# A change to a kernel

A Trainium2 kernel in raw Bass. Each change is traced through the code before it is run; then its result is given, and at the end why.

## The inputs

From the reference program:

~~~python
D_MODEL = 1024
BATCH = 1
SEQ = 512
DEPTH = 1
CHUNK = 64
Q_BLOCK = 128
MEM_LEN = 256
SB_HEADS = 8
SB_HEAD_DIM = 64
SB_W = SB_HEADS * SB_HEAD_DIM
RET_HEADS = 8
RET_QK_DIM = 64
RET_V_DIM = 128
RET_QK_W = RET_HEADS * RET_QK_DIM
RET_V_W = RET_HEADS * RET_V_DIM
ROPE_BASE = 10000.0
IN_SPLITS = (SB_W, SB_W, SB_W, RET_QK_W, RET_QK_W, RET_V_W, RET_V_W, D_MODEL, D_MODEL)
IN_W = sum(IN_SPLITS)
X_HEADS = 4
X_HEAD_DIM = D_MODEL // X_HEADS
N_EXPERTS = 32
TOP_K = 4
D_FF = D_MODEL
SWIGLU_LIMIT = 7.0
SWIGLU_ALPHA = 1.702
EXPERT_BLOCK = 128
NORM_EPS = 1e-5
kernel_name = "hybrid_stickbreak_retention_xattn_moe"
_drawn_inputs = setup_inputs
def setup_inputs(seed: int = 0) -> dict:
    key = jax.random.key(seed)
    ks = jax.random.split(key, 20)
    f32 = jnp.float32
    def w(k, shape, fan_in):
        return jax.random.normal(k, shape, f32) * fan_in ** -0.5
    def gain(k, shape):
        return 1.0 + 0.02 * jax.random.normal(k, shape, f32)
    L = DEPTH
    return {
        "x": jax.random.normal(ks[0], (BATCH, SEQ, D_MODEL), f32),
        "mem": jax.random.normal(ks[1], (BATCH, MEM_LEN, D_MODEL), f32),
        "g_mix": gain(ks[2], (L, D_MODEL)),
        "w_in": w(ks[3], (L, D_MODEL, IN_W), D_MODEL),
        "w_sb_o": w(ks[4], (L, SB_W, D_MODEL), SB_W),
        "w_ret_o": w(ks[5], (L, RET_V_W, D_MODEL), RET_V_W),
        "w_mix_out": w(ks[6], (L, D_MODEL, D_MODEL), D_MODEL),
        "g_xattn": gain(ks[7], (L, D_MODEL)),
        "g_mem": gain(ks[8], (L, D_MODEL)),
        "w_cq": w(ks[9], (L, D_MODEL, D_MODEL), D_MODEL),
        "w_ckv": w(ks[10], (L, D_MODEL, 2 * D_MODEL), D_MODEL),
        "w_co": w(ks[11], (L, D_MODEL, D_MODEL), D_MODEL),
        "g_moe": gain(ks[12], (L, D_MODEL)),
        "w_router": w(ks[13], (L, D_MODEL, N_EXPERTS), D_MODEL),
        "b_router": 0.01 * jax.random.normal(ks[14], (L, N_EXPERTS), f32),
        "w_exp_in": w(ks[15], (L, N_EXPERTS, D_MODEL, 2 * D_FF), D_MODEL),
        "b_exp_in": 0.01 * jax.random.normal(ks[16], (L, N_EXPERTS, 2 * D_FF), f32),
        "w_exp_out": w(ks[17], (L, N_EXPERTS, D_FF, D_MODEL), D_FF),
        "b_exp_out": 0.01 * jax.random.normal(ks[18], (L, N_EXPERTS, D_MODEL), f32),
        "g_final": gain(ks[19], (D_MODEL,)),
    }
def setup_inputs(seed=0):
    import zlib
    import numpy as np
    out = dict(_drawn_inputs(seed))
    spreads = {}
    factors = {'g_xattn': 3.022,
     'g_mem': 4.384,
     'b_exp_in': 37.054,
     'b_exp_out': 42.805,
     'g_final': 8.027,
     'g_moe': 5.034,
     'b_router': 7.202}
    for name, (base, spread) in spreads.items():
        noise = np.random.default_rng([zlib.crc32(name.encode()), seed]).standard_normal(out[name].shape)
        drawn = base * np.exp(spread * noise) if base else spread * noise
        out[name] = __import__('jax').numpy.asarray(drawn.astype(out[name].dtype))
    for name, factor in factors.items():
        out[name] = (out[name] * factor).astype(out[name].dtype)
    return out
~~~

## The kernel

This version passes the check below. Parts that the changes do not touch are left out, as marked.

~~~python
from contextlib import ExitStack
import numpy as np
import concourse.bass as bass
from concourse import mybir
ALU = mybir.AluOpType
ACT = mybir.ActivationFunctionType
F32 = mybir.dt.float32
F32R = mybir.dt.float32r
BF16 = mybir.dt.bfloat16
U32 = mybir.dt.uint32
AX = mybir.AxisListType
P = 128
T = 512
TT = T // P
D = 1024
KT = D // P
M = 256
MT = M // P
HEADS = 8
# ... lines 20 to 27 left out
BC = 3 * D // 2
# ... lines 29 to 40 left out
PC = CH // 2
SPL = 6
AHEAD = 5
ROWS = 8
W1 = KT
# ... lines 46 to 52 stand in the diff
         ("rg0", "N", 2, 4, 512, "act"), ("rg1", "N", 2, 4, 512, "act"),
         ("gs0", "T", 2, 4, T, "act"), ("gs1", "T", 2, 4, T, "act"),
         ("gr0", "T", 2, 4, T, "act"), ("gr1", "T", 2, 4, T, "act"),
         ("so0", "T", 1, 4, T, "dve"), ("ro0", "T", 2, 4, T, "dve"),
         ("so1", "T", 1, 4, T, "dve"), ("ro1", "T", 2, 4, T, "dve"),
# ... lines 58 to 66 left out
class Slab:
    def __init__(self, spec, chunk0, tile0, prev):
        self.name, self.kind, self.chunks, self.tiles, self.cols, self.owner = spec
        self.chunk0 = chunk0
        self.tile0 = tile0
        self.out0 = prev.get(self.owner, 0)
def lay_slabs():
    slabs, chunk, tile, outs = {}, 0, 0, {"act": 0, "dve": 0}
# ... lines 75 to 83 left out
        slabs[s.name] = s
# ... lines 85 to 108 left out
def layer_kernel(nc, x, mem, g_mix, w_in, w_sb_o, w_ret_o, w_mix_out, g_xattn, g_mem, w_cq, w_ckv, w_co,
                 g_moe, w_router, b_router, w_exp_in, b_exp_in, w_exp_out, b_exp_out, g_final,
                 c_mats, c_rot, c_dec, c_tok, out):
    slabs, DENSE, outs_total = lay_slabs()
# ... lines 113 to 118 left out
    with ExitStack() as ctx:
# ... lines 120 to 128 left out
        work = sb("work", [P, 15360])
        ps = ctx.enter_context(nc.psum_tensor("ps", [P, 8, 512], F32))
        op2 = early("op2", [P, 4096], F32R)
        raw = early("raw", [P, RAW, CH])
        wh = early("wh", [P, SPL, PC], F32R)
        wl = early("wl", [P, SPL, PC], F32R)
# ... lines 135 to 142 left out
        bias_f = sb("bias_f", [P, 2 * D + D])
        bias_b = sb("bias_b", [P, 2 * D + D], BF16)
# ... lines 145 to 154 left out
        cur = small[:, 84:92].rearrange("p (t o) -> p t o", t=TT)
        def w_(a, n):
            return work[:, a:a + n]
        def view(a, tiles, n):
            return w_(a, tiles * n).rearrange("p (t n) -> p t n", t=tiles)
# ... lines 160 to 174 stand in the diff
        q_x, k_x, v_x = view(0, KT, T), view(4096, KT, M), view(6144, MT, D)
        mem_nat = view(12288, MT, D)
        prob = view(12288, 4, M)
        prob_t = view(13312, 2, MT * T)
        neg_from_r, neg_ones_r = (op2[:, 1536 + P * n:1536 + P * n + P] for n in range(2))
        def soft_parts(h, kb):
            n = T - P * kb
            if h % 2 == 0:
                return acts[:, OFF[kb]:OFF[kb] + n], acts[:, 1280 + OFF[kb]:1280 + OFF[kb] + n]
            low = {0: acts[:, 2560:3072], 1: op2[:, 3584:3968], 2: bias[:, 1280:1536], 3: bsel[:, :]}[kb]
            return bias[:, OFF[kb]:OFF[kb] + n], low
        h_nat = view(0, TT, D)
        h_t = view(4096, 4, T)
        g_moe_b = w_(7168, D)
        mats2 = view(12288, 4, P)
        before, ones, iota, exp_rows = (mats2[:, n, :] for n in range(4))
        logit = view(12800, TT, NE)
        before_b, ones_b = (w_(15104 + 64 * n, 64).bitcast(BF16) for n in range(2))
        sel_b = w_(15232, 64).bitcast(BF16).rearrange("p (t e) -> p t e", t=TT)
        g_moe_c = small[:, 0:8]
        logit_t = work[:, 6656:7168]
        square = w_(0, 4096).rearrange("p (t n) -> p t n", t=8)
# ... lines 197 to 248 left out
        op_h = oph[:, :].rearrange("p (t n) -> p t n", t=KT)
        op_l = opl[:, :].rearrange("p (t n) -> p t n", t=KT)
        op2_h = op2[:, 0:2048].rearrange("p (t n) -> p t n", t=4)
        op2_l = op2[:, 2048:4096].rearrange("p (t n) -> p t n", t=4)
# ... lines 253 to 258 left out
        w_hi, w_lo, w_used = sem("w_hi"), sem("w_lo"), sem("w_used")
        in_x = [sem(f"in_x{t}") for t in range(TT)]
        in_mats, in_cols, in_rot, in_mem, in_res = (
            sem(n) for n in ("in_mats", "in_cols", "in_rot", "in_mem", "in_res"))
# ... lines 263 to 266 left out
        tile_done = sem("tile_done")
        tile_out = {"act": sem("tile_out_act"), "dve": sem("tile_out_dve")}
        tr_done, op_hi, op_lo = sem("tr_done"), sem("op_hi"), sem("op_lo")
        z_done, soft_raw, soft_done, zc_done, wexp_done, wts_done, o_done, o_hi, o_lo = (
            sem(n) for n in ("z_done", "soft_raw", "soft_done", "zc_done", "wexp_done", "wts_done", "o_done", "o_hi", "o_lo"))
        ln_done, neg_ready, soft_hi, soft_lo = (sem(n) for n in ("ln_done", "neg_ready", "soft_hi", "soft_lo"))
        rot_done, rot_out = sem("rot_done"), sem("rot_out")
# ... lines 274 to 294 left out
        def dense_source(g):
# ... lines 296 to 298 left out
            half, name = g - s.chunk0, s.name
            order = list(slabs)
            if order.index(name) < 13:
                src, col = w_in[0], order.index(name)
# ... lines 303 to 306 left out
            return src[half * 512:(half + 1) * 512, col * 512:(col + 1) * 512].rearrange("(a p) n -> p a n", p=P)
# ... lines 308 to 315 left out
        class Chain:
            def __init__(self, eng, s):
                self.eng, self.s, self.n = eng, s, 0
            def __call__(self, ins):
                ins.then_inc(self.s, 1)
# ... lines 321 to 354 stand in the diff
                if hd >= 1:
                    pe.wait_ge(op_lo, 5 * KT + 2 * (hd - 1) + dt + 1)
                for m in range(MT):
                    a = hd * XD + dt * P
                    ins = nc.tensor.matmul(ps[:, 6 + dt, :], v_x[:, m, a:a + P],
# ... lines 360 to 363 left out
        def _(sp):
            for t in range(TT):
                sp.dma_start(x_nat[:, t, :], x[0, t * P:(t + 1) * P, :]).then_inc(in_x[t], 16)
            for g in range(DENSE):
                if g >= RAW:
                    sp.wait_ge(w_lo, 2 * (g - RAW + 1))
# ... lines 370 to 373 left out
            for c in range(EC):
                if c == 0:
                    sp.wait_ge(w_used, 2 * (slabs["mv1"].chunk0 + slabs["mv1"].chunks))
                elif 2 <= c < 6:
                    sp.wait_ge(w_lo, 2 * (DENSE - RAW + c - 1))
                elif c == 6:
                    sp.wait_ge(w_used, DP)
# ... lines 381 to 383 left out
            def refill(p, now, after=None):
                for c in range(EC):
                    if c < W1 and after is None:
                        continue
                    sp.wait_ge(w_used, p * EC + (DP + c - 3))
# ... lines 389 to 391 left out
            for c in range(W1):
                sp.wait_ge(w_used, DP + c + 1)
# ... lines 394 to 404 left out
            with sp.If(n > 0):
                with sp.Fori(0, OVER) as j:
                    with sp.If(j < n):
                        b = sp.value_load(table[0:1, bass.ds(j, 1)], min_val=0, max_val=OB - 1)
                        sp.wait_ge(w_used, j * EC + (DP + NE * EC))
# ... lines 410 to 420 left out
        def _(pool):
            pool.dma_start(ident, c_mats[0]).then_inc(in_mats, 16)
            for dst, src, done in ((gmix_c, g_mix, in_gmix), (gxat_c, g_xattn, in_cols), (gmem_c, g_mem, in_cols)):
                with nc.allow_non_contiguous_dma(reason="a gain for each channel"):
                    pool.dma_start(dst, src[0].rearrange("(k p) -> p k", p=P)).then_inc(done, 16)
# ... lines 426 to 445 stand in the diff
                    pool.wait_ge(rot_out, 8)
                if h >= 2:
                    pool.wait_ge(sc_out, 4 * (h - 1))
                pool.dma_start(decay[:, h % 2, :], c_dec[h]).then_inc(in_dec[h % 2], 16)
            pool.wait_ge(tr_done, TR_RET)
# ... lines 451 to 460 left out
            for r in range(3):
                rows = slice(32 * r, 32 * r + 32)
                pool.dma_start(bias_f[rows, 0:2 * D], b_exp_in[0]).then_inc(in_bias, 16)
                pool.dma_start(bias_f[rows, 2 * D:3 * D], b_exp_out[0]).then_inc(in_bias, 16)
            pool.wait_ge(in_bias, 96)
            nc.gpsimd.tensor_scalar(bias_f[0:96, D:2 * D], bias_f[0:96, D:2 * D], 1.0, None, ALU.add).then_inc(b_one, 1)
# ... lines 467 to 476 left out
            def bias_of(dst, e):
                nc.gpsimd.tensor_copy(dst, exp_rows[0:96, bass.ds(e, 1)].to_broadcast([96, 32])).then_inc(sel_ready, 1)
# ... lines 479 to 549 left out
        def _(act):
            chain = Chain(act, act_chain)
            def split(g):
                slot = g % SPL
                c = g // 2
                if g % 2 == 0:
                    act.wait_ge(w_landed[c % RAW], 16 * (c // RAW + 1))
                if g >= SPL:
                    act.wait_ge(w_used, g - SPL + 1)
                nc.scalar.activation(wh[:, slot, :], raw[:, c % RAW, g % 2 * PC:(g % 2 + 1) * PC], ACT.Copy).then_inc(w_hi, 1)
            def take(name, f, meanwhile={}):
                s = slabs[name]
                for c in range(2 * s.chunks):
                    if 2 * s.chunk0 + c + AHEAD < DP:
                        split(2 * s.chunk0 + c + AHEAD)
                    if c in meanwhile:
                        meanwhile[c]()
                if s.owner != "act":
                    return
                for t in range(s.tiles):
                    if t < s.tiles - 1:
                        act.wait_ge(tile_done, s.tile0 + t + 1)
                    else:
                        act.wait_ge(w_used, 2 * (s.chunk0 + s.chunks))
                    f(t).then_inc(tile_out["act"], 1)
# ... lines 575 to 582 left out
            def operand_hi(dst, n0, tiles, cols, gain=None, first_tr=0, first=0):
                for k in range(first, tiles):
                    act.wait_ge(tr_done, first_tr + k + 1)
                    src = ps[:, 4 + k % 4, 0:cols]
                    nc.scalar.activation(dst[:, k, :], src, ACT.Copy,
# ... lines 588 to 600 left out
            split(0)
            act.wait_ge(in_gmix, 16)
            operand_hi(op_h, 0, KT, T, gmix_c, 0)
            for g in range(1, AHEAD):
                split(g)
            def copy(dst, scale=1.0):
                def f(t):
                    return nc.scalar.activation(dst[:, t, :], ps[:, t, 0:dst.shape[2]], ACT.Copy, scale=scale)
# ... lines 609 to 644 stand in the diff
                    return nc.scalar.activation(v_r[:, t, n * 512:(n + 1) * 512], ps[:, t, :], ACT.Copy)
                take(f"rv{n}", into)
            for n in range(2):
                def into(t, n=n):
                    return nc.scalar.activation(y_r[:, t, n * 512:(n + 1) * 512], ps[:, t, :], ACT.Silu)
                take(f"rg{n}", into)
            act.preload_act_table_set("sqrt_and_others")
            for h in range(HEADS):
# ... lines 653 to 656 left out
                for t in range(TT):
                    act.wait_ge(ro_out, 4 * h + t + 1)
                    yv = y_r[:, t, h * P:(h + 1) * P]
                    nc.scalar.activation(yv, yv, ACT.Copy, scale=rs[:, t:t + 1]).then_inc(y_done, 1)
            for n in range(2):
                def into(t, n=n):
                    return nc.scalar.activation(m_sb[:, 4 * n + t, :], ps[:, t, :], ACT.Sigmoid)
                take(f"gs{n}", into)
# ... lines 665 to 678 left out
            act.wait_ge(w_used, 2 * slabs["ro1"].chunk0 + 4)
            for k in range(KT):
                act.wait_ge(tile_out["dve"], (slabs["ro0"].out0 if k < 4 else slabs["ro1"].out0 - 4) + k + 1)
                nc.scalar.activation(op_h[:, k, :], m_sb[:, k, :], ACT.Copy).then_inc(op_hi, 1)
            take("mo0", None)
            take("mo1", None)
            act.wait_ge(tile_out["dve"], MIXED)
# ... lines 686 to 708 left out
            for part in range(3):
                if part:
                    act.wait_ge(b_lo, part)
                nc.scalar.activation(bias_b[0:96 - 32 * part, :], bias_f[0:96 - 32 * part, :], ACT.Copy).then_inc(b_hi, 1)
            act.preload_act_table_set("sqrt_and_others")
            def squares(half):
                acc = (ss, ss_more)[half]
                for t in range(TT):
                    act.wait_ge(tile_out["dve"], slabs[f"co{half}"].out0 + t + 1)
                    nc.scalar.activation(square[:, 4 * half + t, :], res[:, t, half * 512:(half + 1) * 512], ACT.Square,
                                         accum_out=acc[:, t:t + 1]).then_inc(n_sq, 1)
            def router_tile(k):
# ... lines 721 to 723 left out
                nc.scalar.activation(h_t[:, k % 4, :], ps[:, ROUTER_BANK[k], :], ACT.Copy).then_inc(ht_out, 1)
# ... lines 725 to 741 left out
            nc.scalar.activation(logit_t, ps[:, 4, :], ACT.Copy).then_inc(lgt_out, 1)
# ... lines 743 to 751 left out
            def x_keep(n, g):
                act.wait_ge(xt_made, n + 1)
                nc.scalar.activation(x_t(g).rearrange("p (b k) n -> p b k n", b=2),
                                     ps[:, 6:8, 0:4 * CAP].rearrange("p b (k n) -> p b k n", k=4)[:, :, :, 0:32 * g], ACT.Copy).then_inc(xt_kept, 1)
# ... lines 756 to 765 left out
            def y_keep(n, g, dst, tiles, c, down_end, first=False):
                act.wait_ge(w_used, down_end)
                if not first:
                    act.wait_ge(y_stored, n * 64)
                if g > 2:
                    nc.scalar.activation(y_sb[:, 2, :], ps[:, 5, 0:256], ACT.Copy).then_inc(y_third, 1)
                nc.scalar.activation(y_sb[:, 0:2, :], ps[:, 4, :].rearrange("p (j n) -> p j n", j=2), ACT.Copy).then_inc(y_kept, 1)
# ... lines 773 to 810 left out
            with act.If(n > 0):
                act.wait_ge(zero_ready, 1)
                act.dma_start(y_over.rearrange("(c p) d -> p c d", p=CAP),
                              xrows.unsqueeze(1).to_broadcast([CAP, NC - NE, D])).then_inc(zero_stored, 16)
# ... lines 815 to 822 left out
            for t in range(TT):
# ... lines 824 to 828 left out
                if t < TT - 1:
# ... lines 830 to 832 left out
                    nc.scalar.activation(o_sb[:, t % 2, :], res[:, t, :], ACT.Copy, scale=rstd[:, t:t + 1]).then_inc(o_scaled, 1)
        @block.vector
        def _(dve):
            chain = Chain(dve, dve_chain)
            def split(g):
                dve.wait_ge(w_hi, g + 1)
                slot = g % SPL
                nc.vector.tensor_tensor(wl[:, slot, :], raw[:, g // 2 % RAW, g % 2 * PC:(g % 2 + 1) * PC], wh[:, slot, :], ALU.subtract).then_inc(w_lo, 1)
            def take(name, f, meanwhile={}):
                s = slabs[name]
                for c in range(2 * s.chunks):
                    if 2 * s.chunk0 + c + AHEAD < DP:
                        split(2 * s.chunk0 + c + AHEAD)
                    if c in meanwhile:
                        meanwhile[c]()
                if s.owner != "dve":
                    return
                for t in range(s.tiles):
                    if t < s.tiles - 1:
                        dve.wait_ge(tile_done, s.tile0 + t + 1)
                    else:
                        dve.wait_ge(w_used, 2 * (s.chunk0 + s.chunks))
                    f(t).then_inc(tile_out["dve"], 1)
            def norm_scale(xv, dst, tiles, acc, rs, sq_n, inv_n):
# ... lines 857 to 861 left out
                for t in range(tiles):
                    nc.vector.tensor_scalar(dst[:, t, :], xv[:, t, :], rs[:, t:t + 1], None, ALU.mult).then_inc(n_xs, 1)
            def operand_lo(dst, hi, n0, tiles, cols, gain=None, first=0):
                for k in range(first, tiles):
                    dve.wait_ge(op_hi, n0 + k + 1)
                    src = ps[:, 4 + k % 4, 0:cols]
                    if gain is None:
                        ins = nc.vector.tensor_tensor(dst[:, k, :], src, hi[:, k, :], ALU.subtract)
                    else:
                        ins = nc.vector.scalar_tensor_tensor(dst[:, k, :], src, gain[:, k:k + 1], hi[:, k, :],
                                                             ALU.mult, ALU.subtract)
                    ins.then_inc(op_lo, 1)
            for t in range(TT):
                dve.wait_ge(n_sq, t + 1)
                chain(nc.vector.tensor_scalar(rstd[:, t:t + 1], ss[:, t:t + 1], 1.0 / D, EPS, ALU.mult, ALU.add))
                chain.wait()
                nc.vector.reciprocal(rstd[:, t:t + 1], rstd[:, t:t + 1]).then_inc(n_inv, 1)
                dve.wait_ge(n_sqrt, t + 1)
                nc.vector.tensor_scalar(x_nat[:, t, :], x_nat[:, t, :], rstd[:, t:t + 1], None, ALU.mult).then_inc(n_xs, 1)
            split(0)
# ... lines 882 to 915 stand in the diff
                v = (q_r, k_r)[u // 4][:, u % 4, :]
                dve.wait_ge(rot_done, u + 1)
                if u >= 2:
                    dve.wait_ge(rot_out, u - 1)
                chain(nc.vector.tensor_tensor(rot_tmp[:, u % 2, :], ps[:, 4 + u % 4, :], sine, ALU.mult))
                chain(nc.vector.tensor_tensor(v, v, cosine, ALU.mult))
                chain.wait()
                nc.vector.tensor_tensor(v, v, rot_tmp[:, u % 2, :], ALU.add).then_inc(rot_out, 1)
            for name in ("rv0", "rv1", "rg0"):
                take(name, None)
            def decayed(h):
# ... lines 927 to 929 left out
                for kb in range(4):
# ... lines 931 to 933 left out
                    ins = nc.vector.tensor_tensor(scores[:, h % 2, OFFA[kb]:OFFA[kb] + near], ps[:, 4 + kb, 0:near],
                                                  decay[:, h % 2, 0:near], ALU.mult)
                    for b in range(2, n // P):
                        ins = nc.vector.scalar_tensor_tensor(
                            scores[:, h % 2, OFFA[kb] + b * P:OFFA[kb] + b * P + P], ps[:, 4 + kb, b * P:b * P + P],
                            float(np.exp(LOG_DECAY[h] * P * (b - 1))), decay[:, h % 2, P:2 * P], ALU.mult, ALU.mult)
                    ins.then_inc(sc_out, 1)
            def normed(g):
# ... lines 942 to 956 left out
                for t in range(TT):
                    yv = y_r[:, t, g * P:(g + 1) * P]
                    nc.vector.scalar_tensor_tensor(yv, bank[:, t, :], mv[:, 0, t:t + 1], yv,
                                                   ALU.subtract, ALU.mult).then_inc(ro_out, 1)
# ... lines 961 to 963 left out
            dve.wait_ge(tile_out["act"], slabs["rg1"].out0 + 4)
# ... lines 965 to 971 left out
            dve.wait_ge(tile_out["act"], GATED)
# ... lines 973 to 991 left out
            for k in range(KT):
                dve.wait_ge(op_hi, 3 * KT + k + 1)
                nc.vector.tensor_tensor(op_l[:, k, :], m_sb[:, k, :], op_h[:, k, :], ALU.subtract).then_inc(op_lo, 1)
# ... lines 995 to 1006 left out
            for u in range(XH * TT + 2):
# ... lines 1008 to 1020 left out
                if u >= 2:
# ... lines 1022 to 1026 left out
                    dst = prob_t[:, hd % 2, :].rearrange("p (m n) -> p m n", m=MT)[:, :, t * P:(t + 1) * P]
                    nc.vector.tensor_copy(dst, ps[:, 4 + v % 2, 0:M].rearrange("p (m n) -> p m n", m=MT)).then_inc(xt_out, 1)
# ... lines 1029 to 1031 left out
            for n in range(2):
# ... lines 1033 to 1036 left out
                if n == 0:
                    for part in range(2):
                        rows = slice(0, 64 - 32 * part)
                        dve.wait_ge(b_hi, part + 1)
                        nc.vector.tensor_tensor(bias_f[rows, :], bias_f[rows, :], bias_b[rows, :], ALU.subtract).then_inc(b_lo, 1)
# ... lines 1042 to 1089 left out
            def index(n, g):
                dve.wait_ge(idx_done, n + 1)
                nc.vector.tensor_copy(idx[0:32 * g, :], ps[0:32 * g, 3, 0:1]).then_inc(idx_out, 1)
# ... lines 1093 to 1190 left out
            def swiglu(n, g, up_end, first=False):
                dve.wait_ge(w_used, up_end)
# ... lines 1193 to 1221 left out
            with dve.If(n > 0):
# ... lines 1223 to 1229 left out
                for u in range(TT * TOPK):
# ... lines 1231 to 1233 left out
                    nc.vector.scalar_tensor_tensor(res[:, u // TOPK, :], y_rows[:, u % ROWS, :], g2[:, u:u + 1],
                                                   res[:, u // TOPK, :], ALU.mult, ALU.add).then_inc(over_used, 1)
                dve.wait_ge(over_used, TT * TOPK)
            for t in range(TT):
                for k in range(TOPK):
# ... lines 1239 to 1242 left out
                    nc.vector.scalar_tensor_tensor(res[:, t, :], y_rows[:, u % ROWS, :], gate[:, t, k:k + 1], res[:, t, :],
                                                   ALU.mult, ALU.add).then_inc(row_used, 1)
# ... lines 1245 to 1255 left out
        def _(pe):
            def three(o, a_hi_, a_lo_, b_hi_, b_lo_, start, stop):
                nc.tensor.matmul(o, a_hi_, b_hi_, start=start, stop=False)
                nc.tensor.matmul(o, a_hi_, b_lo_, start=False, stop=False)
                return nc.tensor.matmul(o, a_lo_, b_hi_, start=False, stop=stop)
            def project(name, oh_, ol_, ready=None, meanwhile={}, free={}):
                s = slabs[name]
                for c in range(2 * s.chunks):
                    g = 2 * s.chunk0 + c
                    pe.wait_ge(w_lo, g + 1)
                    w_h, w_l = (v[:, g % SPL, :].rearrange("p (a n) -> p a n", a=2) for v in (wh, wl))
                    for t in range(s.tiles):
                        if c == 0 and s.bank_free[t]:
                            owner, count = s.bank_free[t]
                            pe.wait_ge(tile_out[owner], count)
                        if c == 0 and t in free:
                            pe.wait_ge(*free[t])
                        for a in range(2):
                            k = 2 * c + a
                            if ready and t == 0:
                                pe.wait_ge(ready[0], ready[1] + k + 1)
                            first, last = k == 0, k == 4 * s.chunks - 1
                            o = ps[:, t, 0:s.cols]
                            cut = slice(t * P, (t + 1) * P)
                            if s.kind == "T":
                                ins = three(o, w_h[:, a, cut], w_l[:, a, cut], oh_[:, k, :], ol_[:, k, :], first, last)
                            else:
                                ins = three(o, oh_[:, k, cut], ol_[:, k, cut], w_h[:, a, :], w_l[:, a, :], first, last)
                        if t == s.tiles - 1:
                            ins.then_inc(w_used, 1)
                        elif c == 2 * s.chunks - 1:
                            ins.then_inc(tile_done, 1)
                    if c in meanwhile:
                        meanwhile[c]()
# ... lines 1290 to 1298 left out
                pe.wait_ge(n_xs, t + 1)
                for k in range(4):
                    ins = nc.tensor.transpose(ps[:, 4 + k, t * P:(t + 1) * P], x_nat[:, t, k * P:(k + 1) * P], ident)
                    if t == TT - 1:
                        ins.then_inc(tr_done, 1)
# ... lines 1304 to 1344 stand in the diff
                project(name, op_h, op_l)
            def retention_scores(h):
                r = 64 * (h % 2)
                for kb in range(4):
                    n = T - P * kb
                    if h >= 1:
                        pe.wait_ge(sc_out, 4 * (h - 1) + kb + 1)
                    nc.tensor.matmul(ps[:, 4 + kb, 0:n], k_r[r:r + 64, h // 2, kb * P:(kb + 1) * P],
                                     q_r[r:r + 64, h // 2, kb * P:T], start=True, stop=True).then_inc(sc_done, 1)
            pe.wait_ge(rot_out, 8)
            retention_scores(0)
            project("rg1", op_h, op_l)
            for h in range(1, HEADS + 1):
                if h < HEADS:
                    retention_scores(h)
                if h >= 1:
                    g = h - 1
                    pe.wait_ge(sc_out, 4 * (g + 1))
                    if g < 2:
                        pe.wait_ge(tile_out["act"], slabs["rg1"].out0 + g + 1)
# ... lines 1365 to 1373 left out
            pe.wait_ge(y_done, 4 * HEADS)
# ... lines 1375 to 1393 left out
            pe.wait_ge(tile_out["act"], outs_total["act"])
# ... lines 1395 to 1414 left out
            def router_transposes(half):
                for t in range(TT):
                    pe.wait_ge(tile_out["dve"], slabs[f"co{half}"].out0 + t + 1)
# ... lines 1418 to 1421 left out
            def router_product(half):
# ... lines 1423 to 1431 left out
                ins.then_inc((lg_half, lgt_done)[half], 1)
# ... lines 1433 to 1449 left out
            def index(n, g, first=False):
                pe.wait_ge(pick_ready, n + 1)
                if not first:
                    pe.wait_ge(idx_out, n)
                for t in range(TT):
                    for c in range(2):
                        ins = nc.tensor.matmul(ps[0:32 * g, 3, 0:1], pick[:, t, 0:32 * g], tok_b[:, t, c:c + 1],
                                               start=(t == 0 and c == 0), stop=(t == TT - 1 and c == 1))
                ins.then_inc(idx_done, 1)
# ... lines 1459 to 1475 left out
            def up(n, g, sel, first=False):
# ... lines 1477 to 1481 left out
                for j in range(g):
                    for s in range(4):
                        ins = nc.tensor.matmul(ps[32 * s:32 * s + 32, j, :], sel_now, b_in[:, s, :, :], start=True, stop=False,
                                               tile_position=(0, 32 * s), skip_group_check=True)
# ... lines 1486 to 1488 left out
                for k in range(KT):
# ... lines 1490 to 1495 left out
                    ins.then_inc(w_used, 1)
            def y_bank(s, j):
                return ps[32 * s:32 * s + 32, 4 + j // 2, j % 2 * 256:j % 2 * 256 + 256]
            def down(n, g, sel, first=False):
# ... lines 1500 to 1503 left out
                for j in range(g):
                    for s in range(4):
                        ins = nc.tensor.matmul(y_bank(s, j), sel_old, b_out[:, s, :], start=(j % 2 == 0), stop=False,
                                               tile_position=(0, 32 * s), skip_group_check=True)
                ins.then_inc(sel_used, 1)
                at = act_t(g)
                for q in range(W2):
                    pe.wait_ge(w_ring[W1 + q], n * 16 + 16)
                    w = ring[:, W1 + q, :].rearrange("p (a s n) -> p a s n", a=2, s=4)
                    for a in range(2):
                        for j in range(g):
                            for s in range(4):
                                ins = nc.tensor.matmul(y_bank(s, j), at[:, a, j, q, :], w[:, a, s, :], start=False,
                                                       stop=(q == W2 - 1 and a == 1), tile_position=(0, 32 * s),
                                                       skip_group_check=True)
                    ins.then_inc(w_used, 1)
# ... lines 1520 to 1533 left out
            def step(p, i, to_turn=True, to_index=True):
# ... lines 1535 to 1537 left out
                if to_index:
                    index(p + 2, CYCLE[(i + 2) % 3])
# ... lines 1540 to 1549 left out
            n = pe.value_load(n_over, min_val=0, max_val=OVER)
            with pe.If(n > 0):
                with pe.Fori(0, OVER) as j:
                    with pe.If(j < n):
                        index(j + NE, GR)
                        x_turn(j + NE)
# ... lines 1556 to 1561 stand in the diff
TR_RET = 2 * KT
_S, _N, _O = lay_slabs()
MIXED = _S["mo1"].out0 + 4
GATED = _S["gr1"].out0 + 4
_INS = ["x", "mem", "g_mix", "w_in", "w_sb_o", "w_ret_o", "w_mix_out", "g_xattn", "g_mem", "w_cq", "w_ckv", "w_co",
        "g_moe", "w_router", "b_router", "w_exp_in", "b_exp_in", "w_exp_out", "b_exp_out", "g_final"]
def kernel(**inputs):
# ... lines 1569 to 1574 left out
    for name, a in given.items():
        arrays[f"in_{name}"] = a
        args.append(nc.dram_tensor(f"in_{name}", a.shape, mybir.dt.from_np(a.dtype), kind="ExternalInput").ap())
    args.append(nc.dram_tensor("out_rows", (1, T, D), F32, kind="ExternalOutput").ap())
# ... lines 1579 to 1581 left out
~~~

## The check

Each version is built for the chip and then run in the instruction-level simulator with its race detector on. The run must end, and the outputs must be finite and agree with the reference within bounds. A version can fail by a data race, a semaphore race, a deadlock, NaN or inf, wrong values, a read of memory that it has not written, or a refusal by the build. The simulator fills memory that was never written with NaN and refuses most reads of bytes that still belong to an earlier tile.

## Change 1, to the kernel above

~~~diff
--- before.py
+++ after.py
@@ -46,7 +46,9 @@
 W2 = KT // 2
 EC = W1 + W2
 SILU_MAX = float(np.float32(ALPHA * LIMIT / (1.0 + np.exp(-ALPHA * LIMIT))))
-LAG = 3
+PAIRS = HEADS // 2
+UNITS = [(p, kb) for p in range(PAIRS) for kb in (3, 2, 1, 0)]
+RING = 3
 SLABS = [("sbq", "T", 2, 4, T, "act"), ("sbk", "T", 2, 4, T, "act"), ("sbv", "N", 2, 4, 512, "act"),
          ("rq", "T", 2, 4, T, "act"), ("rk", "T", 2, 4, T, "act"),
          ("rv0", "N", 2, 4, 512, "act"), ("rv1", "N", 2, 4, 512, "act"),
@@ -160,15 +162,14 @@
         neg_from, neg_ones, rot_swap = (w_(14976 + P * n, P) for n in range(3))
         x_nat = view(0, TT, D)
         q_sb, k_sb, v_sb = view(0, 4, T), view(2048, 4, T), view(4096, TT, 512)
-        abs_z = view(6144, 3, 512)
-        soft = view(7680, 2, 1280)
-        wts = view(10240, 2, 1280)
-        q_r, k_r, v_r = view(0, 4, T), view(2048, 4, T), view(4096, TT, D)
-        y_r = view(8192, TT, D)
-        cosine, sine = w_(12288, T), w_(12800, T)
-        rot_tmp = view(13312, 2, T)
-        decay = view(12288, 2, 2 * P)
-        scores = view(12800, 2, 1280)
+        soft = w_(6144, RING * 1024).rearrange("p (r h n) -> p r h n", r=RING, h=2)
+        wts = w_(9216, RING * 1024).rearrange("p (r h n) -> p r h n", r=RING, h=2)
+        q_r, k_r, v_r = view(12800, 4, T), view(2560, 4, T), view(4608, TT, D)
+        y_r = view(8704, TT, D)
+        cosine, sine = w_(0, T), w_(T, T)
+        rot_tmp = view(1024, 2, T)
+        decay = view(14848, 2, 2 * P)
+        scores = view(0, 2, 1280)
         m_sb, m_ret = view(0, KT, T), view(4096, KT, T)
         res = view(8192, TT, D)
         xs2 = view(0, TT, D)
@@ -321,34 +322,21 @@
                 self.n += 1
             def wait(self):
                 self.eng.wait_ge(self.s, self.n)
-        def head_out_act(act, h):
-            act.wait_ge(o_done, h + 1)
-            r = 64 * (h % 2)
-            nc.scalar.activation(op2_h[r:r + 64, h // 2, :], ps[r:r + 64, 6 + h % 2, :], ACT.Copy).then_inc(o_hi, 1)
+        def pair_out_act(act, p):
+            act.wait_ge(o_done, 4 * p + 4)
+            nc.scalar.activation(op2_h[:, p, :], ps[:, 6, :], ACT.Copy).then_inc(o_hi, 1)
         def cross_hi(act, hd):
             for dt in range(2):
                 act.wait_ge(xo_done, 2 * hd + dt + 1)
                 nc.scalar.activation(op_h[:, 2 * hd + dt, :], ps[:, 6 + dt, :], ACT.Copy).then_inc(op_hi, 1)
-        def head_out_dve(dve, h):
-            dve.wait_ge(o_hi, h + 1)
-            r = 64 * (h % 2)
-            nc.vector.tensor_tensor(op2_l[r:r + 64, h // 2, :], ps[r:r + 64, 6 + h % 2, :], op2_h[r:r + 64, h // 2, :],
-                                    ALU.subtract).then_inc(o_lo, 1)
+        def pair_out_dve(dve, p):
+            dve.wait_ge(o_hi, p + 1)
+            nc.vector.tensor_tensor(op2_l[:, p, :], ps[:, 6, :], op2_h[:, p, :], ALU.subtract).then_inc(o_lo, 1)
         def cross_lo(dve, hd):
             for dt in range(2):
                 k = 2 * hd + dt
                 dve.wait_ge(op_hi, 5 * KT + k + 1)
                 nc.vector.tensor_tensor(op_l[:, k, :], ps[:, 6 + dt, :], op_h[:, k, :], ALU.subtract).then_inc(op_lo, 1)
-        def head_out(pe, h):
-            pe.wait_ge(wts_done, 4 * h + 4)
-            if h >= 2:
-                pe.wait_ge(o_lo, h - 1)
-            for kb in range(4):
-                n = T - P * kb
-                ins = nc.tensor.matmul(ps[:, 6 + h % 2, kb * P:T], v_sb[:, kb, (h // 2) * P:(h // 2 + 1) * P],
-                                       wts[:, h % 2, OFF[kb]:OFF[kb] + n], start=(kb == 0), stop=(kb == 3),
-                                       skip_group_check=True)
-            ins.then_inc(o_done, 1)
         def cross_out(pe, hd):
             pe.wait_ge(xt_out, TT * (hd + 1))
             for dt in range(2):
@@ -426,20 +414,17 @@
             pool.dma_start(w_(14976, 3 * P).rearrange("p (c n) -> p c n", c=3),
                            c_mats[1:4].rearrange("c p n -> p c n")).then_inc(in_neg, 16)
             def keep_before(view_):
-                return nc.gpsimd.affine_select(out=view_, in_=view_, pattern=[[1, P]], compare_op=ALU.is_gt, fill=0.0,
+                return nc.gpsimd.affine_select(out=view_, in_=view_, pattern=[[0, 2], [1, P]], compare_op=ALU.is_gt, fill=0.0,
                                                base=0, channel_multiplier=-1)
-            units = [(h, kb) for h in range(HEADS) for kb in (3, 2, 1, 0)]
-            for step in range(len(units) + LAG):
-                if step < len(units):
-                    h, kb = units[step]
+            for step in range(len(UNITS) + 2):
+                if step >= 2:
+                    pool.wait_ge(wexp_done, step - 1)
+                    keep_before(wts[:, (step - 2) % RING, :, 0:P]).then_inc(wts_done, 1)
+                if step < len(UNITS):
                     pool.wait_ge(soft_raw, step + 1)
-                    keep_before(soft[:, h % 2, OFF[kb]:OFF[kb] + P]).then_inc(soft_done, 1)
-                if step >= LAG:
-                    h, kb = units[step - LAG]
-                    pool.wait_ge(wexp_done, step - LAG + 1)
-                    keep_before(wts[:, h % 2, OFF[kb]:OFF[kb] + P]).then_inc(wts_done, 1)
-            pool.wait_ge(o_done, HEADS)
-            pool.dma_start(w_(12288, 2 * T).rearrange("p (c n) -> p c n", c=2),
+                    keep_before(soft[:, step % RING, :, 0:P]).then_inc(soft_done, 1)
+            pool.wait_ge(o_done, len(UNITS))
+            pool.dma_start(w_(0, 2 * T).rearrange("p (c n) -> p c n", c=2),
                            c_rot.rearrange("c p n -> p c n")).then_inc(in_rot, 16)
             for h in range(HEADS):
                 if h == 0:
@@ -609,36 +594,45 @@
                 return f
             take("sbq", copy(q_sb, 64 ** -0.5))
             take("sbk", copy(k_sb))
-            take("sbv", copy(v_sb))
+            def fill_out(name, dst, t, nth):
+                sl = slabs[name]
+                if nth < 3:
+                    act.wait_ge(tile_done, sl.tile0 + nth + 1)
+                else:
+                    act.wait_ge(w_used, 2 * (sl.chunk0 + sl.chunks))
+                nc.scalar.activation(dst[:, t, :], ps[:, 7, :], ACT.Copy).then_inc(tile_out["act"], 1)
             act.preload_act_table_set("natural_log_exp_and_others")
-            units = [(h, kb) for h in range(HEADS) for kb in (3, 2, 1, 0)]
-            for step in range(len(units) + LAG):
-                if step < len(units):
-                    h, kb = units[step]
+            for step in range(len(UNITS) + 3):
+                if step < len(UNITS):
+                    p, kb = UNITS[step]
                     n = T - P * kb
-                    z = abs_z[:, step % 3, 0:n]
+                    z = soft[:, step % RING, :, 0:n]
                     act.wait_ge(z_done, step + 1)
-                    if step >= 3:
-                        act.wait_ge(soft_raw, step - 2)
-                    chain(nc.scalar.activation(z, ps[:, step % 6, 0:n], ACT.Abs))
+                    if step >= RING:
+                        act.wait_ge(soft_lo, step - RING + 1)
+                    b = 2 * (step % RING)
+                    chain(nc.scalar.activation(z, ps[:, b:b + 2, 0:n], ACT.Abs))
+                if 2 <= step < len(UNITS) + 2:
+                    u = step - 2
+                    n_u = T - P * UNITS[u][1]
+                    act.wait_ge(zc_done, u + 1)
+                    if u >= RING:
+                        act.wait_ge(o_done, u - RING + 1)
+                    b = 2 * (u % RING)
+                    nc.scalar.activation(wts[:, u % RING, :, 0:n_u], ps[:, b:b + 2, 0:n_u], ACT.Exp).then_inc(wexp_done, 1)
+                if step < len(UNITS):
                     chain.wait()
                     chain(nc.scalar.activation(z, z, ACT.Exp, scale=-1.0))
                     chain.wait()
                     nc.scalar.activation(z, z, ACT.Ln, bias=1.0).then_inc(ln_done, 1)
-                if step >= LAG:
-                    u = step - LAG
-                    h, kb = units[u]
-                    n = T - P * kb
-                    act.wait_ge(zc_done, u + 1)
-                    if h >= 2 and kb == 3:
-                        act.wait_ge(o_done, h - 1)
-                    nc.scalar.activation(wts[:, h % 2, OFF[kb]:OFF[kb] + n], ps[:, u % 6, 0:n],
-                                         ACT.Exp).then_inc(wexp_done, 1)
-                if step >= LAG + 5 and (step - LAG) % 4 == 1 and step < len(units):
-                    head_out_act(act, (step - LAG - 5) // 4)
-            head_out_act(act, HEADS - 2)
-            head_out_act(act, HEADS - 1)
-            take("rq", copy(q_r))
+                if step in V_DONE:
+                    fill_out("sbv", v_sb, 3 - V_DONE.index(step), V_DONE.index(step))
+                if step in R_DONE:
+                    fill_out("rq", q_r, R_DONE.index(step), R_DONE.index(step))
+                for g in range(*SPLIT_AT.get(step, (0, 0))):
+                    split(2 * slabs["sbv"].chunk0 + g)
+                if step >= 6 and step % 4 == 2:
+                    pair_out_act(act, step // 4 - 1)
             take("rk", copy(k_r))
             for n in range(2):
                 def into(t, n=n):
@@ -882,34 +876,35 @@
             operand_lo(op_l, op_h, 0, KT, T, gmix_c)
             for g in range(1, AHEAD):
                 split(g)
-            for name in ("sbq", "sbk", "sbv"):
+            for name in ("sbq", "sbk"):
                 take(name, None)
-            units = [(h, kb) for h in range(HEADS) for kb in (3, 2, 1, 0)]
             dve.wait_ge(in_neg, 16)
             nc.vector.tensor_copy(neg_from_r, neg_from).then_inc(neg_ready, 1)
             nc.vector.tensor_copy(neg_ones_r, neg_ones).then_inc(neg_ready, 1)
-            for step in range(len(units) + 1):
-                if step < len(units):
-                    h, kb = units[step]
+            for step in range(len(UNITS) + 3):
+                if step < len(UNITS):
+                    p, kb = UNITS[step]
                     n = T - P * kb
+                    b = 2 * (step % RING)
+                    z = soft[:, step % RING, :, 0:n]
                     dve.wait_ge(ln_done, step + 1)
-                    nc.vector.scalar_tensor_tensor(soft[:, h % 2, OFF[kb]:OFF[kb] + n], ps[:, step % 6, 0:n], 0.0,
-                                                   abs_z[:, step % 3, 0:n], ALU.max, ALU.add).then_inc(soft_raw, 1)
-                    u = step
-                    high, low = soft_parts(h, kb)
-                    whole = soft[:, h % 2, OFF[kb]:OFF[kb] + T - P * kb]
-                    dve.wait_ge(soft_done, u + 1)
-                    if h >= 2 and kb == 3:
-                        dve.wait_ge(zc_done, 4 * (h - 1))
-                    nc.vector.tensor_copy(high, whole).then_inc(soft_hi, 1)
-                    dve.wait_ge(soft_hi, u + 1)
-                    nc.vector.tensor_tensor(low, whole, high, ALU.subtract).then_inc(soft_lo, 1)
-                if step >= 10 and step % 4 == 2:
-                    head_out_dve(dve, step // 4 - 2)
-            dve.wait_ge(zc_done, len(units))
-            head_out_dve(dve, HEADS - 2)
-            head_out_dve(dve, HEADS - 1)
-            take("rq", None)
+                    nc.vector.scalar_tensor_tensor(z, ps[:, b:b + 2, 0:n], 0.0, z, ALU.max, ALU.add).then_inc(soft_raw, 1)
+                for g in range(*SPLIT_AT.get(step, (0, 0))):
+                    split(2 * slabs["sbv"].chunk0 + g)
+                if step < len(UNITS):
+                    dve.wait_ge(soft_done, step + 1)
+                    if p >= 1 and kb == 3:
+                        dve.wait_ge(zc_done, 4 * p)
+                    for hh in range(2):
+                        high, low = soft_parts(hh, kb)
+                        nc.vector.tensor_copy(high, z[:, hh, :]).then_inc(soft_hi, 1)
+                    dve.wait_ge(soft_hi, 2 * step + 2)
+                    for hh in range(2):
+                        high, low = soft_parts(hh, kb)
+                        ins = nc.vector.tensor_tensor(low, z[:, hh, :], high, ALU.subtract)
+                    ins.then_inc(soft_lo, 1)
+                if step >= 6 and step % 4 == 2:
+                    pair_out_dve(dve, step // 4 - 1)
             take("rk", None)
             dve.wait_ge(in_rot, 16)
             for u in range(8):
@@ -1304,41 +1299,84 @@
             transposes(x_nat, TT, 0, range(4, KT))
             project("sbq", op_h, op_l, (op_lo, 0))
             project("sbk", op_h, op_l)
-            project("sbv", op_h, op_l)
-            pe.wait_ge(neg_ready, 2)
-            units = [(h, kb) for h in range(HEADS) for kb in (3, 2, 1, 0)]
-            pe.wait_ge(tile_out["act"], 12)
-            for step in range(len(units) + LAG + 2):
-                if step < len(units):
-                    h, kb = units[step]
-                    n = T - P * kb
-                    r = 64 * (h % 2)
-                    if step >= 6:
-                        pe.wait_ge(wexp_done, step - 5)
-                    nc.tensor.matmul(ps[:, step % 6, 0:n], k_sb[r:r + 64, h // 2, kb * P:(kb + 1) * P],
-                                     q_sb[r:r + 64, h // 2, kb * P:T], start=True, stop=True).then_inc(z_done, 1)
-                if LAG <= step < len(units) + LAG:
-                    u = step - LAG
-                    h, kb = units[u]
-                    pe.wait_ge(soft_lo, u + 1)
+            def fill(name, nth, t, half):
+                sl = slabs[name]
+                if half == 0:
+                    pe.wait_ge(tile_out["act"], sl.out0 + nth)
+                for c in (2 * half, 2 * half + 1):
+                    g = 2 * sl.chunk0 + c
+                    if nth == 0:
+                        pe.wait_ge(w_lo, g + 1)
+                    w_h, w_l = (v[:, g % SPL, :].rearrange("p (a n) -> p a n", a=2) for v in (wh, wl))
+                    cut = slice(t * P, (t + 1) * P)
+                    for a in range(2):
+                        k = 2 * c + a
+                        if sl.kind == "T":
+                            ins = three(ps[:, 7, :], w_h[:, a, cut], w_l[:, a, cut], op_h[:, k, :], op_l[:, k, :], k == 0, k == KT - 1)
+                        else:
+                            ins = three(ps[:, 7, :], op_h[:, k, cut], op_l[:, k, cut], w_h[:, a, :], w_l[:, a, :], k == 0, k == KT - 1)
+                    if nth == 3:
+                        ins.then_inc(w_used, 1)
+                    elif c == 3:
+                        ins.then_inc(tile_done, 1)
+            def z_pair(u):
+                p, kb = UNITS[u]
+                n = T - P * kb
+                if u >= RING:
+                    pe.wait_ge(wexp_done, u - RING + 1)
+                for hh in range(2):
+                    r = 64 * hh
+                    ins = nc.tensor.matmul(ps[:, 2 * (u % RING) + hh, 0:n], k_sb[r:r + 64, p, kb * P:(kb + 1) * P],
+                                           q_sb[r:r + 64, p, kb * P:T], start=True, stop=True)
+                ins.then_inc(z_done, 1)
+            def less_soft(u):
+                p, kb = UNITS[u]
+                pe.wait_ge(soft_lo, u + 1)
+                for hh in range(2):
                     for b in range(3, kb - 1, -1):
                         n = T - P * b
-                        for part in soft_parts(h, b):
-                            ins = nc.tensor.matmul(ps[:, u % 6, P * (b - kb):P * (b - kb) + n],
+                        for part in soft_parts(hh, b):
+                            ins = nc.tensor.matmul(ps[:, 2 * (u % RING) + hh, P * (b - kb):P * (b - kb) + n],
                                                    neg_from_r if b == kb else neg_ones_r, part, start=False, stop=True,
                                                    skip_group_check=True)
-                    ins.then_inc(zc_done, 1)
-                if step >= LAG + 5 and (step - LAG) % 4 == 1:
-                    head_out(pe, (step - LAG - 5) // 4)
-            pe.wait_ge(wexp_done, len(units))
-            project("rq", op_h, op_l)
+                ins.then_inc(zc_done, 1)
+            def pair_out(u):
+                p, kb = UNITS[u]
+                n = T - P * kb
+                pe.wait_ge(wts_done, u + 1)
+                if p == 0:
+                    pe.wait_ge(tile_out["act"], slabs["sbv"].out0 + 4 - kb)
+                elif kb == 3:
+                    pe.wait_ge(o_lo, p)
+                for hh in range(2):
+                    a = p * P + 64 * hh
+                    ins = nc.tensor.matmul(ps[64 * hh:64 * hh + 64, 6, kb * P:T], v_sb[:, kb, a:a + 64], wts[:, u % RING, hh, 0:n],
+                                           start=(kb == 3), stop=(kb == 0), tile_position=(0, 64 * hh), skip_group_check=True)
+                ins.then_inc(o_done, 1)
+            fill("sbv", 0, 3, 0)
+            pe.wait_ge(neg_ready, 2)
+            pe.wait_ge(tile_out["act"], 8)
+            for step in range(len(UNITS) + 3):
+                if step < len(UNITS):
+                    z_pair(step)
+                if step in V_PIECES:
+                    nth, half = divmod(V_PIECES.index(step) + 1, 2)
+                    fill("sbv", nth, 3 - nth, half)
+                if step in R_PIECES:
+                    nth, half = divmod(R_PIECES.index(step), 2)
+                    fill("rq", nth, nth, half)
+                if 2 <= step < len(UNITS) + 2:
+                    less_soft(step - 2)
+                if step >= 3:
+                    pair_out(step - 3)
+            pe.wait_ge(wexp_done, len(UNITS))
             project("rk", op_h, op_l)
             pe.wait_ge(tile_out["act"], 20)
             for u in range(8):
                 if u >= 4:
                     pe.wait_ge(rot_out, u - 3)
                 elif u == 0:
-                    pe.wait_ge(o_lo, HEADS)
+                    pe.wait_ge(o_lo, PAIRS)
                 nc.tensor.matmul(ps[:, 4 + u % 4, :], rot_swap, (q_r, k_r)[u // 4][:, u % 4, :], start=True,
                                  stop=True).then_inc(rot_done, 1)
             for name in ("rv0", "rv1", "rg0"):
@@ -1556,6 +1594,11 @@
                         up(j + NE, GR, j * 2 + (2 * NE + 1))
                         act_turn(j + NE, GR, j + (NE + 1))
                         down(j + NE, GR, j * 2 + (2 * NE + 2))
+V_PIECES = (0, 1, 2, 3, 4, 5, 6)
+V_DONE = (0, 2, 4, 6)
+R_PIECES = (7, 8, 9, 11, 13, 16, 17, 18)
+R_DONE = (8, 11, 16, 18)
+SPLIT_AT = {1: (5, 6), 7: (6, 8), 10: (8, 9), 12: (9, 10), 18: (10, 13)}
 OFF = {3: 0, 2: 128, 1: 384, 0: 768}
 OFFA = {0: 0, 1: 512, 2: 896, 3: 1152}
 ROUTER_BANK = (4, 5, 6, 7, 5, 6, 7, 0)
~~~

### Trace

1. The hunks in order:
- LAG goes; PAIRS=4, UNITS (16 pairs of p and kb), RING=3 arrive.
- Work views move: soft 6144–9216, wts 9216–12288, k_r 2560–4608, v_r 4608–8704, y_r 8704–12800, q_r 12800–14848, cosine/sine 0–1024, rot_tmp 1024–2048, decay 14848–15360, scores 0–2560.
- Head outputs become pair outputs in bank 6 (o_done, o_hi, o_lo).
- Pool masks two heads per instruction and loads cosine at 0.
- ACT: paired Abs/Exp/Ln, fill_out from bank 7, splits from SPLIT_AT.
- DVE: paired softplus and high/low parts.
- PE: fill, z_pair, less_soft, pair_out.
- Step tables at the end.

2. Views: does a new tenant arrive before the old reader leaves? Cosine over q_sb follows `pool.wait_ge(o_done, len(UNITS))`, which PE posts after every z matmul. k_r covers k_sb and 512 columns of v_sb; its writer waits for the rk products, issued on PE after all of pair_out, and the Trainium skill's TensorE page says matmuls complete in program order. v_r and y_r cover soft and wts, both dead by then, since PE passed `soft_lo` 16 and `wts_done` 16. q_r is filled inside the loop; 12800–14848 meets neither wts (ends 12288) nor the matrices (from 14976).

3. Does decay destroy rot_swap at 15232–15360? decay[:,1] is 15104–15360, so it does. Pool waits `rot_out` 8 at h==0, before both loads, and rot_out follows rot_done. Closed. Scores over cosine and rot_tmp: retention_scores(0) waits rot_out 8, and DVE writes only after those products. m_sb over scores: ACT writes gs0 after waiting for ro_out of h=7, t=3, so PE has finished with scores. The mem_nat and res loads are in left-out lines; the `tr_done, TR_RET` wait is printed just before them.

4. PSUM ring. Unit u uses banks 2(u%3) and the next, so 0–5. z_pair(3) waits wexp_done 1, so bank pair 0 has been read by Exp. DVE reads z after ln_done, hence after Abs; less_soft waits soft_lo u+1, hence after DVE; Exp waits zc_done u+1. No two engines share a bank unordered.

5. Soft ring. Abs for unit 3 writes slot 0 after `soft_lo` 1. soft_lo sits on the second head's subtraction, the last reader, on a FIFO queue. soft_hi counts two a unit and the wait is 2*step+2: unit 0 needs 2, unit 15 needs 32. The high/low buffers carry over within a pair; unit 4 waits zc_done 4, when all reads of pair 0 are done. Wts slot: Exp for unit 3 waits o_done 1.

6. Circular waits, middle step s=8. PE: z_pair(8) needs wexp_done 6, unit 5, from ACT step 7. The rq fill needs w_lo 15 and 16. less_soft(6) needs soft_lo 7, DVE step 6. pair_out(5) needs wts_done 6, Pool step 7. ACT step 8 needs z_done 9, soft_lo 6, then zc_done 7 from PE step 8, o_done 4. Pool step 8 needs wexp_done 7, then soft_raw 9. DVE step 8 needs ln_done 9 and soft_done 9, and being kb==3 with p=2, zc_done 8: less_soft(7) at PE step 9. PE step 9 begins with wexp_done 7, ACT step 8, and soft_lo 8, DVE step 7. No cycle.

7. Fills. sbv nth 0 half 0 precedes the loop and waits tile_out 8. Half 1 is at step 0, tiles 1–3 at steps 1–6. PE step 1 waits tile_out 9, from ACT step 0, whose `tile_done` arrives in PE step 0. PE step 6: fill(3,1), less_soft(4), then pair_out(3) waits tile_out 12. ACT step 6 needs zc_done 5, already issued ahead of that wait, then w_used 12, also ahead. Its later pair_out_act(0) waits o_done 4, but after the fill_out. No cycle. rq: tile 1 starts at step 9 after tile_out 13 (ACT step 8); tile 2 at 13 after ACT 11; tile 3 at 17 after ACT 16; its end at 18 is met by ACT 18. Bank 7 is thus drained before each refill.

8. Splits. take("sbk") ends at half-chunk 4+3+5=12. SPLIT_AT with base 8 gives 13; 14, 15; 16; 17; 18, 19, 20, and take("rk") resumes at 16+0+5=21. None is skipped or doubled. Each waits w_used g-5: 13 needs 8 (sbk finished); 14 and 15 need 9, 10 from PE step 5; 16 and 17 need 11, 12 from PE step 6; 18 and 19 need 13, 14 from step 17; 20 needs 15 from step 18. The ring of six slots holds 8–13 while sbv repeats its four chunks, and w_used rises only at nth==3. DVE's step-7 split sits between soft_raw and the low parts and waits for ACT's end of step 7; ACT 7 needs zc_done 6, hence soft_lo 6 from DVE step 5. Closes.

9. Bank 6 accumulation: the first product is now kb=3 on columns 384–511 with start=True. Are columns 0–383 stale? The Trainium skill's PSUM page says first_mm clears the bits of the whole bank over the quadrants written, and a later matmul overwrites where the bit is clear. kb=2 overwrites 256–383 and adds on 384–511; kb=0 completes all. The two heads write partitions 0–63 and 64–127, separate quadrants. Pair p≥1 starts after o_lo p: DVE step 4p+2, PE unit 4p at step 4p+3, while o_done 4p comes at PE step 4p+2. Ordered and free of a cycle.

10. op2_h[:,3,:] is 1536–2047, over neg_from_r and neg_ones_r. It is written at ACT step 18 after o_done 16; the last less_soft was PE step 17. op2_l[:,3,:] covers the 3584–3968 low part, after o_hi 4. Both close.

11. Operands and after the loop: Pool touches SBUF only; pattern [[0,2],[1,P]] tests column minus partition for each head, as before. DVE has one PSUM input. The rk project waits wexp_done 16 for banks 0–3; rotations wait o_lo PAIRS=4 (bank 6) and tile_out 20 (bank 7). pair_out_act and pair_out_dve run at steps 6, 10, 14, 18, giving p=0..3.

12. Forecast: no fault appears in the printed lines. The riskiest access is PE's step-6 wait for the v tile, closed by issuing less_soft(4) and fill(3,1) before it; the residual risk lies in left-out users of the moved views. A pass is expected.

Verdict before the run: it passes the check (chance of passing: 82 in 100).

### Result

The version passed the check. It also gave the right result on a Trainium2 chip.

## Why change 1 passed

A near version failed with a data race:

~~~text
RaceCondition: Single-core race (core 0)
READ(work) without proper synchronization with prior op WRITE(work) that updates in_rot to 16, but this READ only waited on in_rot >= 0. The prior op is SDMA packets on SWDGE queue 0 (qPoolDynamic) engines 0,1,2,3,4,5,6,7,8,9,10,11,12,13,14,15 (#5 on engine 0).
Prior Instruction I-1072 :  PL DMACopy wait:S[o_done]>=16 out=[dt.float32@work_set+12288:[[15360, 128], [512, 2], [1, 512]]] in=[dt.float32@in_c_rot_set:[[512, 128], [65536, 2], [1, 512]]] queue=qPoolDynamic mode=Copy oob_is_err=True cce_op=AluOpType.bypass single_packet=False ant_dge_precooked=False  update:S[in_rot]+=16
[cut]
~~~

From that version to this one:

~~~diff
--- before.py
+++ after.py
@@ -425,5 +425,5 @@
                     keep_before(soft[:, step % RING, :, 0:P]).then_inc(soft_done, 1)
             pool.wait_ge(o_done, len(UNITS))
-            pool.dma_start(w_(12288, 2 * T).rearrange("p (c n) -> p c n", c=2),
+            pool.dma_start(w_(0, 2 * T).rearrange("p (c n) -> p c n", c=2),
                            c_rot.rearrange("c p n -> p c n")).then_inc(in_rot, 16)
             for h in range(HEADS):
~~~

The change moves many views inside `work`, so the easiest break is a view whose DMA target and declared offset no longer agree. Here `cosine, sine = w_(0, T), w_(T, T)` is filled by `pool.dma_start(w_(0, 2 * T)...)`, after `pool.wait_ge(o_done, len(UNITS))`. That wait puts the load behind the z matmuls that read `q_sb` at 0–2048, since PE issues them before the last `pair_out`. DVE reads the tables only after `dve.wait_ge(in_rot, 16)`.

The near version differs in that one target: it still wrote `w_(12288, 2 * T)`, and the message shows the DMA's output at `work_set+12288`. In this layout 12288–13312 holds the last 512 columns of `y_r` and the first 512 of `q_r` (12800–14848). The "rq" fill writes `q_r` on ACT during the loop, and the load would land on its first tile while `cosine` at 0 kept the old `q_sb` values. The reader is cut from the message; likely it is a reader of `q_r`'s first tile that never waits on `in_rot`, such as PE's `rot_swap` product, which comes before any DVE product. With the target at 0, the DMA meets neither `q_r` nor `y_r`. The governing rule, from the message, is that a read needs proper synchronization with the DMA that wrote its bytes: its own wait on the DMA's semaphore gives that, and so does a wait on a signal from an engine that has waited on it.

The trace in hindsight. The forecast was right. Step 2 decided it: it placed the cosine load at 0 over `q_sb`, behind `o_done`, and `q_r` clear of `wts` and the matrices. It left unsaid the `in_rot` wait that orders DVE's reads.

Step 4 holds: its quoted waits, with the `z_done` wait ahead of Abs, order each unit's accesses to banks 0–5. Step 2 is loose in "k_r covers k_sb": 2560–4608 covers only the last 1536 columns of `k_sb` (2048–4096), which leaves the verdict unchanged. The counts hold: the splits give 13 to 20, `rk` resumes at 21, `pair_out_act` runs at 6, 10, 14, 18.

Step 3 rested on left-out lines for the `mem_nat` and `res` loads; its last wait on `ro_out` is printed, as `act.wait_ge(ro_out, 4 * h + t + 1)`. The run settles those doubts for the simulator, and the chip's right result supports it.

To carry over. When a change moves views inside one shared buffer, match each DMA that names a raw offset with the moved view it fills, then check that its readers wait on that DMA's semaphore or on a signal from an engine that has waited on it.
